# A change to a kernel

A Trainium2 kernel in raw Bass. Each change is traced through the code before it is run; then its result is given, and at the end why.

## The inputs

From the reference program:

~~~python
D_MODEL = 1024
BATCH = 1
SEQ = 256
DEPTH = 1
DEC_BATCH = 8
DEC_SEQ = 16
PAST_LEN = 512
CHUNK = 64
Q_BLOCK = 128
TOK_BLOCK = 128
EPS = 1e-6
H_A = 8
KVH_A = 2
GRP_A = H_A // KVH_A
DH_A = 64
H_IDX = 8
D_IDX = 64
TOPK_MAX = 256
H_B = 4
DK_B = 64
DV_B = 128
ROT_BASE = 10000.0
W_A = H_A * DH_A
W_B = H_B * DV_B
D_MIX = W_A + W_B
SPLIT_SIZES = (H_A * DH_A, KVH_A * DH_A, KVH_A * DH_A, H_IDX * D_IDX, D_IDX, H_IDX,
               H_B * DK_B, H_B * DK_B, H_B * DV_B, W_B)
D_IN = H_A * DH_A + 2 * KVH_A * DH_A + H_IDX * D_IDX + D_IDX + H_IDX + 2 * H_B * DK_B + H_B * DV_B + W_B
N_KEYS = 128
N_EXPERTS = N_KEYS * N_KEYS
PEER_HEADS = 8
PEER_TOPK = 16
D_PKEY = 256
D_PHALF = D_PKEY // 2
kernel_name = 'hybrid_dsa_retention_peer_stream_step'
_drawn_inputs = setup_inputs
def setup_inputs(seed: int = 0) -> dict:
    key = jax.random.key(seed)
    ks = jax.random.split(key, 16)
    def nrm(k, shape, s):
        return jax.random.normal(k, shape, jnp.float32) * s
    return {
        'x_prompt': nrm(ks[0], (BATCH, SEQ, D_MODEL), 1.0),
        'x_sample': nrm(ks[1], (DEC_BATCH, DEC_SEQ, D_MODEL), 1.0),
        'cache_attn_k': nrm(ks[2], (DEPTH, DEC_BATCH, PAST_LEN, KVH_A, DH_A), 1.0),
        'cache_attn_v': nrm(ks[3], (DEPTH, DEC_BATCH, PAST_LEN, KVH_A, DH_A), 1.0),
        'cache_idx_k': nrm(ks[4], (DEPTH, DEC_BATCH, PAST_LEN, D_IDX), 1.0),
        'state_retention': nrm(ks[5], (DEPTH, DEC_BATCH, H_B, DK_B, DV_B), 0.5),
        'ln1_g': 1.0 + nrm(ks[6], (DEPTH, D_MODEL), 0.02),
        'w_in': nrm(ks[7], (DEPTH, D_MODEL, D_IN), D_MODEL ** -0.5),
        'w_out': nrm(ks[8], (DEPTH, D_MIX, D_MODEL), D_MIX ** -0.5),
        'ln2_g': 1.0 + nrm(ks[9], (DEPTH, D_MODEL), 0.02),
        'peer_w_query': nrm(ks[10], (DEPTH, D_MODEL, PEER_HEADS * D_PKEY), D_MODEL ** -0.5),
        'peer_keys1': nrm(ks[11], (DEPTH, N_KEYS, D_PHALF), D_PHALF ** -0.5),
        'peer_keys2': nrm(ks[12], (DEPTH, N_KEYS, D_PHALF), D_PHALF ** -0.5),
        'peer_u': nrm(ks[13], (DEPTH, N_EXPERTS, D_MODEL), D_MODEL ** -0.5),
        'peer_v': nrm(ks[14], (DEPTH, N_EXPERTS, D_MODEL), PEER_HEADS ** -0.5),
        'ln_final_g': 1.0 + nrm(ks[15], (D_MODEL,), 0.02),
    }
def setup_inputs(seed=0):
    import zlib
    import numpy as np
    out = dict(_drawn_inputs(seed))
    spreads = {}
    factors = {}
    for name, (base, spread) in spreads.items():
        noise = np.random.default_rng([zlib.crc32(name.encode()), seed]).standard_normal(out[name].shape)
        drawn = base * np.exp(spread * noise) if base else spread * noise
        out[name] = jnp.asarray(drawn.astype(out[name].dtype))
    for name, factor in factors.items():
        out[name] = (out[name] * factor).astype(out[name].dtype)
    return out
~~~

## The kernel

This version passes the check below. Parts that the changes do not touch are left out, as marked.

~~~python
from contextlib import ExitStack
import numpy as np
import concourse.bass as bass
from concourse import mybir
F32 = mybir.dt.float32
BF16 = mybir.dt.bfloat16
U32 = mybir.dt.uint32
ALU = mybir.AluOpType
ACT = mybir.ActivationFunctionType
AX = mybir.AxisListType
P = 128
D = 1024
KC = D // P
TILES = 3
NTOK = TILES * P
STREAMS, STEPS, PAST = 8, 16, 512
HA, KVH, GRP, DH = 8, 2, 4, 64
HI = 8
HB, DK, DV = 4, 64, 128
# ... lines 20 to 23 left out
HP, KP, NK = 8, 16, 128
UNITS = TILES * HP
G = 8
RING = 2
EPS = 1e-6
# ... lines 29 to 32 left out
def constants():
# ... lines 34 to 51 left out
    half = (t // STEPS % 2)[None, :] == (t[:, None] // DK)
# ... lines 53 to 64 left out
def build(nc, a, o):
    with ExitStack() as ctx:
        def sb(name, shape, dt=F32):
            return ctx.enter_context(nc.sbuf_tensor(name, shape, dt))
        def sem(name):
            return ctx.enter_context(nc.semaphore(name))
# ... lines 71 to 85 left out
        sumsq, ms, rstd = sb("sumsq", [P, 9]), sb("ms", [P, 9]), sb("rstd", [P, 9])
# ... lines 87 to 91 left out
        below, gsum, rgsum, euler = sb("below", [P, KP]), sb("gsum", [P, 1]), sb("rgsum", [P, 1]), sb("euler", [P, 1])
# ... lines 93 to 97 left out
        ps = ctx.enter_context(nc.psum_tensor("ps", [P, 8, 512], F32))
        psf = ps[:, :, :].rearrange("p b n -> p (b n)")
# ... lines 100 to 102 left out
        def at(region, off, n):
            return region[:, off:off + n]
# ... lines 105 to 108 left out
        B = wtf[:, SLOT:3 * SLOT]
# ... lines 110 to 139 left out
        g2b = at(keep, 0, D)
# ... lines 141 to 145 left out
        relu1 = at(B, 5888, 1024).rearrange("p (b n) -> p b n", b=2)
# ... lines 147 to 180 left out
        qzb = at(B, 3712, D).rearrange("p (b k g t) -> p b k g t", b=STREAMS, k=KVH, g=GRP)
# ... lines 182 to 185 left out
        h2 = at(work, 0, D)
        h2r = [masks[:, :].rearrange("p (j n) -> p j n", j=2), at(B, 0, 2 * D).rearrange("p (j n) -> p j n", j=2)]
        h2T = at(work, 1024, D).rearrange("p (c t) -> p c t", c=KC)
# ... lines 189 to 192 left out
        hot = at(work, 2688, 512).rearrange("p (e k r) -> p e k r", e=2, k=KP)
        diag = at(work, 3200, G * 64).rearrange("p (s n) -> p s n", s=G)
        spread = at(work, 3712, 2 * 2 * KP).rearrange("p (j e k) -> p j e k", j=2, e=2)
        flat = at(work, 3776, 2 * KP).rearrange("p (e k) -> p e k", e=2)
# ... lines 197 to 199 left out
        best = at(work, 4032, KP)
        besti = at(work, 4048, KP).bitcast(U32)
        rank = at(work, 4064, 32).bitcast(U32).rearrange("p (e k) -> p e k", e=2)
        rankf = at(work, 4096, 32).rearrange("p (e k) -> p e k", e=2)
# ... lines 204 to 209 stand in the diff
            if k == 0:
                return slot(at(rowf, SLOT, SLOT))
            return slot(wt[:, 0 if k < 7 else k - 4, :])
# ... lines 213 to 216 left out
        w_in = {n: sem("w_" + n) for n in ("kv", "qi", "qa", "vb", "qkb", "gb", "out0", "out1", "out2", "out3")}
        q_in = [sem(f"q_in{i}") for i in range(4)]
        x_in = [sem(f"x_in{t}") for t in range(TILES)]
        x_again = [sem(f"x_again{t}") for t in range(TILES)]
        g1_in, ident_in, small_in, keys_in = (sem(n) for n in ("g1_in", "ident_in", "small_in", "keys_in"))
        cs_again, dm_again, s0_in, ret_in, gf_in = (sem(n) for n in ("cs_again", "dm_again", "s0_in", "ret_in", "gf_in"))
        cki_in = [sem(f"cki_in{i}") for i in range(4)]
        ckv_in = [sem(f"ckv_in{i}") for i in range(4)]
        dup_ps, h2r_set, h2r_in = sem("dup_ps"), sem("h2r_set"), sem("h2r_in")
# ... lines 226 to 231 stand in the diff
        vb_ps, vb_sb, qk_ps, rotated, gb_ps, gb_sb = (sem(n) for n in ("vb_ps", "vb_sb", "qk_ps", "rotated", "gb_ps", "gb_sb"))
        kt_ps, kt_sb, w_ps, wz_zero, wz_set = (sem(n) for n in ("kt_ps", "kt_sb", "w_ps", "wz_zero", "wz_set"))
        dots, relued, summed, scored, biased = (sem(n) for n in ("dots", "relued", "summed", "scored", "biased"))
        sc_ps, smax, expd, pscaled, pt_ps, pt_sb, pv_ps, pv_sb = (sem(n) for n in (
            "sc_ps", "smax", "expd", "pscaled", "pt_ps", "pt_sb", "pv_ps", "pv_sb"))
        rt_ps, rt_sb, s_ps, s_masked, kdec = (sem(n) for n in ("rt_ps", "rt_sb", "s_ps", "s_masked", "kdec"))
        o_ps, o_norm, o_var, o_rstd, sp_ps, sp_sb, ss_ps, ss_sb = (sem(n) for n in (
            "o_ps", "o_norm", "o_var", "o_rstd", "sp_ps", "sp_sb", "ss_ps", "ss_sb"))
        q_twice, qz_zero, qz_set, qz_used, kz_set = (sem(n) for n in ("q_twice", "qz_zero", "qz_set", "qz_used", "kz_set"))
        qzb_zero, qzb_set, sel_set = sem("qzb_zero"), sem("qzb_set"), sem("sel_set")
        mt_ps, mt_sb, wout = sem("mt_ps"), sem("mt_sb"), sem("wout")
        h2t_ps, h2t_act, h2t_dve = sem("h2t_ps"), sem("h2t_act"), sem("h2t_dve")
        q_ps, q_sb, sc2_ps, topped, best_set, gexp, chosen, spread_ps, picked = (sem(n) for n in (
            "q_ps", "q_sb", "sc2_ps", "topped", "best_set", "gexp", "chosen", "spread_ps", "picked"))
        dotted, gelued, weighed, diagd, acc, y_init, y_read, y_out = (sem(n) for n in (
            "dotted", "gelued", "weighed", "diagd", "acc", "y_init", "y_read", "y_out"))
        landed = [sem(f"landed{s}") for s in range(G)]
        chain = sem("dve_chain")
# ... lines 250 to 252 left out
        H2_STAT, Y_STAT = (3, 4, 6), (5, 7, 8)
        ATT2 = 154
        Y_BANK = (6, 6, 0)
        Q_LOADS = (0, 1, 2, 3, 2, 1, 0, 1, 2, 3)
# ... lines 257 to 263 stand in the diff
            return q_at(u) + (3 if u == 2 else 5 if u in HURRIED else 11)
        def scores_at(u):
            return {2: 10, 3: 24, 4: 34, 16: 232, 17: 248}.get(u, 16 * u - 34)
# ... lines 267 to 273 stand in the diff
        def spread_psum(u):
            return ps[:, 5 if u else 4, 256:320]
        def own(u):
            return slice(u % RING * KP, (u % RING + 1) * KP)
        class Clock:
            now = -1
            def until(self, n):
                while self.now < n:
                    yield
# ... lines 283 to 288 left out
        def _(sp):
            sp.dma_start(x[:, 0, :], a["x"][0]).then_inc(x_in[0], 16)
            sp.dma_start(g1b, a["ln1_g"].partition_broadcast(P)).then_inc(g1_in, 16)
# ... lines 292 to 303 left out
            sp.dma_start(g2b, a["ln2_g"].partition_broadcast(P)).then_inc(keys_in, 16)
            for e in range(2):
                sp.dma_start(at(rowf, (2 + e) * SLOT, SLOT), a[f"w_out{e}"]).then_inc(w_in[f"out{e}"], 16)
            def load_q(k):
                if k == 1:
                    sp.wait_ge(qa_ps, 3)
                elif 0 < k < 7:
                    sp.wait_ge(q_ps, [u for u in range(UNITS) if q_load(u) < k][-1] + 1)
                dst = wt[:, 0 if k < 7 else k - 4, :] if k else at(rowf, SLOT, SLOT)
                sp.dma_start(dst, a[f"w_q{Q_LOADS[k]}"]).then_inc(q_in[max(0, k - 6)], 16)
            load_q(0)
            sp.wait_ge(kv_sb, TILES)
            for t in range(TILES):
                for k, (c0, c1) in enumerate(((0, P), (P, 2 * P), (2 * P, 2 * P + DH))):
                    sp.dma_start(o["kv"][t][k], kvnat[t][:, c0:c1]).then_inc(kv_out, 16)
            sp.wait_ge(hready, TILES + 1)
            for q in range(2):
                for j in range(2):
                    sp.dma_start(h2r[0][64 * q:64 * q + 64, j, :], h2[64 * j:64 * j + 64, :]).then_inc(h2r_in, 16)
            load_q(1)
# ... lines 324 to 327 left out
            load_q(2)
# ... lines 329 to 331 left out
            load_q(3)
# ... lines 333 to 345 left out
            load_q(4)
# ... lines 347 to 353 left out
            load_q(5)
            sp.wait_ge(mt_ps, TILES)
            load_ckv(2)
            load_ckv(3)
            for b in range(4, STREAMS):
                sp.wait_ge(pv_ps, ATT[2] + b - 3)
                load_ckv(b)
                if b == 4:
                    load_q(6)
            sp.wait_ge(pv_ps, ATT[2] + STREAMS)
# ... lines 364 to 379 stand in the diff
            sp.wait_ge(y_done, 16 * 4)
        @block.gpsimd
        def _(pool):
            def take_rstd(n):
                pool.wait_ge(msd, n + 1)
                pool.tensor_tensor(rstd[:, n:n + 1], ms[:, n:n + 1], half4[:, 0:1], ALU.pow).then_inc(rsd, 1)
# ... lines 386 to 391 left out
            for n in range(TILES):
                take_rstd(n)
            pool.wait_ge(kv_ps, TILES)
# ... lines 395 to 398 left out
            take_rstd(H2_STAT[0])
            def gate_exp(u):
                pool.wait_ge(best_set, u + 1)
                pool.tensor_tensor(ebest[:, u % 2, :], euler[:, 0:1].broadcast_to([P, KP]), below[:], ALU.pow).then_inc(gexp, 1)
            gate_exp(0)
            gates_after = {gate_after(u): u for u in range(1, UNITS)}
            def gather(n):
                s = n % G
                if n % KP == 0:
                    pool.wait_ge(picked, n // KP + 1)
# ... lines 409 to 412 left out
                if n >= G:
                    pool.wait_ge(acc, (n - G) // 2 + 1)
                pool.indirect_dma_start(row[s], None, a["uv"], bass.IndirectOffsetOnAxis(
                    ap=ids[:, own(n // KP).start + n % KP:own(n // KP).start + n % KP + 1], axis=0)).then_inc(landed[s], 16)
            for n in range(UNITS * KP):
# ... lines 418 to 425 left out
                if n == 81:
                    take_rstd(H2_STAT[1])
# ... lines 428 to 432 left out
                if n == 140:
                    take_rstd(Y_STAT[0])
                if n == 142:
                    pool.wait_ge(ss_ps, 1)
# ... lines 437 to 442 stand in the diff
        @block.tensor
        def _(pe):
            def mm(out, lhsT, rhs, start=True, stop=True):
                return nc.tensor.matmul(out, lhsT, rhs, start=start, stop=stop)
# ... lines 447 to 450 left out
            def norm_t(t):
                pe.wait_ge(hready, t + 1)
# ... lines 453 to 470 left out
            def index_queries(t, bank, j0, j1):
                for j in range(j0, j1):
                    for c in range(KC):
                        last = mm(ps[:, bank, j * P:(j + 1) * P], w_qi[:, c, j * P:(j + 1) * P], hT(t, c), c == 0, c == KC - 1)
                if j1 == 4:
                    last.then_inc(qi_ps, 1)
# ... lines 477 to 497 left out
            pe.wait_ge(kv_sb, TILES)
# ... lines 499 to 513 left out
            for b in range(2):
                pe.wait_ge(relued, b + 1)
# ... lines 516 to 542 left out
            for j in range(8):
                last = tr(psf[:, j * P:(j + 1) * P], prob0[:, j, :])
# ... lines 545 to 579 left out
                for c in range(4, KC):
                    out_part(0, e, c)
            def later_qa(j):
# ... lines 583 to 589 stand in the diff
                last.then_inc(dots, 1)
            def sums_1(b):
                pe.wait_ge(relued, DOTS[1] + b + 1)
                for g in range(2):
                    i = 2 * b + g
                    last = mm(ps[:, 3, 0:256], wz[:, i * P:(i + 1) * P], relu1[:, b % 2, g * 256:(g + 1) * 256], i == 0, i == 7)
                last.then_inc(summed, 1)
            def twice(t, i, bank):
                j, e = divmod(i, 2)
                r = slice(64 * j, 64 * j + 64)
                mm(ps[:, bank, :], pair[r, :], h2[r, e * 512:(e + 1) * 512]).then_inc(dup_ps, 1)
            SCORES1 = ((1, 2), (0, 3))
            def scores_1(c):
# ... lines 603 to 608 left out
                for g in range(2):
                    for k in range(KVH):
                        r = slice(64 * k, 64 * k + 64)
# ... lines 612 to 618 stand in the diff
                if t == 2:
                    pe.wait_ge(pv_sb, ATT[2] + STREAMS)
                for c in range(KC):
                    last = tr(ps[:, 3 * (c // 4), (c % 4) * P:(c % 4 + 1) * P], h2[:, c * P:(c + 1) * P])
                last.then_inc(h2t_ps, 1)
            def query_part(u, part):
                t, h = divmod(u, HP)
# ... lines 626 to 639 left out
                for c in (c0, c0 + 1):
                    last = mm(q_psum[:, e * P:(e + 1) * P], w_q(q_load(u))[:, c, col:col + P], h2T[:, c, :], c == 0, c == KC - 1)
                if part == 7:
                    last.then_inc(q_ps, 1)
            def query(u):
                for part in range(8):
                    query_part(u, part)
            def query_scores(u):
                if u == 0:
                    pe.wait_ge(keys_in, 32)
                if u >= 1:
                    pe.wait_ge(topped, u)
                if u >= 2:
                    pe.wait_ge(picked, u if u - 1 in AHEAD else u - 1)
                pe.wait_ge(q_sb, u + 1)
                for e in range(2):
                    last = mm(sc_psum[:, e * P:(e + 1) * P], qT[:, u % 2, e, :], keysT[:, e, :])
                last.then_inc(sc2_ps, 1)
            def spread_out(u):
                pe.wait_ge(chosen, u + 1)
                if u == 0:
                    pe.wait_ge(q_sb, 1)
                elif u not in AHEAD:
                    pe.wait_ge(topped, min(u + 2, UNITS))
                mm(spread_psum(u), pair[:], spread.rearrange("p j e k -> p (j e k)")).then_inc(spread_ps, 1)
            def y_start(t):
                if t == 1:
                    pe.wait_ge(y_read, 1)
                if t == 2:
                    pe.wait_ge(h2r_set, 8)
                pe.wait_ge(x1_done, 2 * t + 2)
                for e in range(2):
                    last = mm(ps[:, Y_BANK[t] + e, :], ident[:], x[:, t, e * 512:(e + 1) * 512], True, False)
                last.then_inc(y_init, 1)
# ... lines 674 to 703 stand in the diff
            pe.wait_ge(qi_sb, 3)
            y_start(0)
            add_experts(0)
# ... lines 707 to 714 left out
            def next_queries():
                for u in range(2, UNITS):
                    yield from until(q_at(u))
                    for part in range(8):
                        query_part(u, part)
                        if part == 7 or part == 3 and u > 3 or part % 2 and u not in HURRIED:
                            yield
            def next_scores():
                for u in range(2, UNITS):
                    yield from until(scores_at(u))
                    query_scores(u)
            def next_spreads():
                for u in range(1, UNITS):
                    yield from until(spread_at(u))
                    spread_out(u)
            PROJECTIONS = ((14, "qkb", 1, 3), (24, "vb", 1, 3), (30, "vb", 2, 2),
                           (36, "gb", 1, 3), (42, "qkb", 2, 2), (48, "gb", 2, 3))
            def projections():
                for start, name, t, bank in PROJECTIONS:
# ... lines 734 to 745 left out
                    if start == 48:
                        pe.wait_ge(gb_sb, 2)
# ... lines 748 to 812 left out
            def retention_2():
                pe.wait_ge(q_twice, 2)
                pe.wait_ge(scored, 3)
                pe.wait_ge(h2r_set, 4)
# ... lines 817 to 859 left out
            def own_sums_2():
                pe.wait_ge(cached, 1)
                for b in range(2):
                    pe.wait_ge(relued, OWN + b + 1)
# ... lines 864 to 866 left out
            def dots_2(b):
                if b == 0:
                    pe.wait_ge(mt_sb, 2)
                    pe.wait_ge(gb_sb, 3)
                if b >= 2:
                    pe.wait_ge(relued, CACHE + b - 1)
# ... lines 873 to 875 left out
            def sums_2(b):
                if b == 0:
                    pe.wait_ge(wz_set, 3)
                pe.wait_ge(relued, CACHE + b + 1)
# ... lines 880 to 919 left out
            def twice_1():
                for i in range(4):
                    yield from until(84 + 4 * i)
                    pe.wait_ge(x1_done, 4)
                    if i > 0:
                        pe.wait_ge(h2r_set, i)
# ... lines 926 to 949 left out
            def later_background():
# ... lines 951 to 977 left out
                twice(2, 0, 0)
                twice(2, 1, 1)
# ... lines 980 to 985 stand in the diff
                    y_start(n // (HP * KP))
                if n > 4:
                    add_experts(n, n % (HP * KP) == HP * KP - 2)
                clock.tick(n, *gens)
        @block.scalar
        def _(act):
            def A(*args, **kw):
                return nc.scalar.activation(*args, **kw)
            def copy(out, in_):
                return A(out, in_, ACT.Copy)
            def bank4(bank):
                return ps[:, bank, :].rearrange("p (c t) -> p c t", c=4)
            def first_square(t):
                act.wait_ge(x_in[t], 16)
                A(hnat[:, t % 2, :], x[:, t, :], ACT.Square, accum_out=sumsq[:, t:t + 1]).then_inc(sqd, 1)
            def first_take(t):
                act.wait_ge(ht_ps, t + 1)
                dst = hT12[:, 0:4, (t - 1) * P:t * P] if t else hT0[:, 0:4, :]
                copy(dst, bank4(2 * (t % 2))).then_inc(ht_act, 1)
# ... lines 1005 to 1010 left out
            for t in range(TILES):
                act.wait_ge(kv_ps, t + 1)
                copy(kvnat[t], ps[:, 6 + t % 2, 0:NKV]).then_inc(kv_sb, 1)
            def index_queries(t, dst, bank):
                act.wait_ge(qi_ps, t + 1)
                for e in range(2):
                    ins = copy(dst[:, :, e::2, :].rearrange("p g j t -> p j g t"),
                               ps[64 * e:64 * e + 64, bank, :].rearrange("p (j g t) -> p j g t", j=4, g=8))
                return ins
            index_queries(0, qiT0[0:64, :, :, :], 4).then_inc(qi_sb, 1)
            for b in range(2):
                act.wait_ge(dots, b + 1)
                A(relu0[:, b * 512:(b + 1) * 512], ps[:, b, :], ACT.Relu).then_inc(relued, 1)
            act.wait_ge(qa_ps, 1)
            copy(qaT0, ps[:, 7, :].rearrange("p (g t) -> p g t", g=GRP)).then_inc(qa_sb, 1)
            act.wait_ge(rt_ps, 1)
            copy(qT0, ps[:, 2, 0:256].rearrange("p (s t) -> p s t", s=2))
            copy(kT0, ps[:, 2, 256:512].rearrange("p (s t) -> p s t", s=2)).then_inc(rt_sb, 1)
            act.wait_ge(smax, 1)
            for j in range(8):
                ins = A(prob0[:, j, :], ps[:, j // 4, j % 4 * P:(j % 4 + 1) * P], ACT.Exp,
                        bias=negmax[:, j:j + 1], scale=DH ** -0.5, accum_out=esum[:, j:j + 1])
            ins.then_inc(expd, 1)
            act.wait_ge(vb_ps, 1)
            copy(vb0, ps[:, 6, :]).then_inc(vb_sb, 1)
            act.wait_ge(pt_ps, 1)
            copy(probT0, psf[:, 0:8 * P]).then_inc(pt_sb, 1)
            act.wait_ge(pv_ps, 1)
            copy(mixT0[:, 0:4, :], bank4(5)).then_inc(pv_sb, 1)
            act.wait_ge(gb_ps, 1)
            A(gs0, ps[:, 7, :], ACT.Silu).then_inc(gb_sb, 1)
            act.wait_ge(mt_ps, 1)
            copy(mixT0[:, 4:8, :], bank4(3)).then_inc(mt_sb, 1)
            def square(n, src, scratch):
                A(scratch, src, ACT.Square, accum_out=sumsq[:, n:n + 1]).then_inc(sqd, 1)
            def h2_take(t):
                act.wait_ge(h2t_ps, t + 1)
                if t > 0:
                    act.wait_ge(q_ps, t * HP)
                copy(h2T[:, 0:4, :], bank4(0)).then_inc(h2t_act, 1)
            def take_q(u):
                act.wait_ge(q_ps, u + 1)
                if u >= 2:
                    act.wait_ge(sc2_ps, u - 1)
                copy(qT[:, u % 2, :, :], q_psum.rearrange("p (e t) -> p e t", e=2)).then_inc(q_sb, 1)
            def later_qi():
                index_queries(2, qiT2[64:128, :, :, :], 7)
                for e in range(2):
                    ins = copy(qiT2[0:64, 0::2, e::2, :].rearrange("p g j t -> p j g t"),
                               ps[64 * e:64 * e + 64, 7, :].rearrange("p (j g t) -> p j g t", j=4, g=8)[:, :, 0::2, :])
                ins.then_inc(qi_sb, 1)
            def relu_1(b):
# ... lines 1063 to 1069 stand in the diff
            def later_qa(b):
                act.wait_ge(qa_ps, b + 2)
                for t in range(2):
                    ins = copy(qaT[t + 1][:, 2 * b:2 * b + 2, :],
                               ps[:, 3 * b, :].rearrange("p (j t s) -> p t j s", j=2, t=2)[:, t, :, :])
                ins.then_inc(qa_sb, 1)
            def exps_1(c):
                act.wait_ge(smax, ATT[1] + c + 1)
                banks = ((1, 2), (0, 3))[c]
                for j in range(4):
                    ins = A(prob1[:, c, j, :], ps[:, banks[j // 2], j % 2 * 256:(j % 2 + 1) * 256], ACT.Exp,
# ... lines 1081 to 1090 stand in the diff
            relu_1(3)
            later_qi()
            take_q(1)
            clock = Clock()
            until = clock.until
            def weigh(n):
                s = n % G
                act.wait_ge(dotted, n + 1)
                A(zact[:, s:s + 1], zdot[:, s:s + 1], ACT.Gelu).then_inc(gelued, 1)
                act.wait_ge(gelued, n + 1)
                g = own(n // KP).start + n % KP
                A(wgt[:, s:s + 1], zact[:, s:s + 1], ACT.Copy, scale=gates[:, g:g + 1]).then_inc(weighed, 1)
                act.wait_ge(weighed, n + 1)
                A(diag[:, s, :], pair[:, 0:64], ACT.Copy, scale=wgt[:, s:s + 1]).then_inc(diagd, 1)
            def next_queries():
                for u in range(2, UNITS):
                    yield from until(take_at(u))
                    take_q(u)
            def natural():
                for start, dst, t, bank, s, done, func in ((33, vb, 1, 3, vb_ps, vb_sb, ACT.Copy), (39, vb, 2, 2, vb_ps, vb_sb, ACT.Copy),
                                                           (45, gs, 1, 3, gb_ps, gb_sb, ACT.Silu), (57, gs, 2, 3, gb_ps, gb_sb, ACT.Silu)):
                    yield from until(start)
                    act.wait_ge(s, t + 1)
                    A(dst[t], ps[:, bank, :], func).then_inc(done, 1)
            def prob_t1(c):
                for half, bank in enumerate((1, 2) if c == 0 else (0, 2)):
                    act.wait_ge(pt_ps, PT[1] + 2 * c + half + 1)
                    copy(probT1[:, half, :, :], bank4(bank)).then_inc(pt_sb, 1)
            def values_1(c):
                act.wait_ge(pv_ps, ATT[1] + c + 1)
                copy(mixT[:, 2 * c:2 * c + 2, :], ps[:, 1 + c, 0:256].rearrange("p (g t) -> p g t", g=2)).then_inc(pv_sb, 1)
            def mix_take(t):
                act.wait_ge(mt_ps, t + 1)
                copy(mixT[:, 4:8, :], bank4(0)).then_inc(mt_sb, 1)
            def own_relu_2(b):
                act.wait_ge(dots, OWN + b + 1)
                act.wait_ge(summed, CACHE + STREAMS)
                A(relu2[:, b, :], ps[:, 3 * b, :], ACT.Relu).then_inc(relued, 1)
            def relu_2(b):
# ... lines 1130 to 1132 left out
                A(relu2[:, b % 2, :], ps[:, 3 * (b % 2), :], ACT.Relu).then_inc(relued, 1)
            def exp_2(b):
# ... lines 1135 to 1137 left out
                A(prob2[:, b % 2, :], psf[:, 0:640], ACT.Exp, bias=negmax[:, 0:1], scale=DH ** -0.5,
                  accum_out=esum[:, 0:1]).then_inc(expd, 1)
            def prob_t2(b):
# ... lines 1141 to 1143 left out
                copy(probT2, psf[:, 1024:1024 + 640]).then_inc(pt_sb, 1)
# ... lines 1145 to 1151 left out
            def background():
# ... lines 1153 to 1164 left out
                copy(rT1, bank4(0)).then_inc(rt_sb, 1)
# ... lines 1166 to 1183 left out
                copy(score2[:, 0:512], ps[:, 2, :]).then_inc(cached, 1)
# ... lines 1185 to 1195 left out
                for b in range(2):
                    copy(rotq2[:, :, b, :, :], rot[2][:, 0:HB, :, :]).then_inc(q_twice, 1)
                yield from until(105)
                act.wait_ge(rt_ps, 3)
                copy(qTd, bank4(0)).then_inc(rt_sb, 1)
                act.wait_ge(rt_ps, 4)
                copy(kTs, ps[:, 1, 0:256].rearrange("p (s t) -> p s t", s=2)).then_inc(rt_sb, 1)
# ... lines 1203 to 1205 left out
                for q in range(4):
                    for e in range(2):
                        for h in range(HB):
                            col = (2 + 2 * q + e) * HB + h
                            ins = A(kz[q][:, h, e, :], rot[2][:, HB + h, :, :].rearrange("p e d -> p (e d)"), ACT.Copy,
                                    scale=kd[:, col:col + 1])
# ... lines 1212 to 1216 left out
                for h in range(HB):
                    A(s0[:, :, h, :], ps[:, 0:4, h * P:(h + 1) * P], ACT.Copy, scale=float(np.exp(STEPS * LG[h]))).then_inc(ss_sb, 1)
# ... lines 1219 to 1224 left out
                for k in range(KVH):
                    r = slice(64 * k, 64 * k + 64)
                    copy(qzb[r, :, k, :, :], qaT[2][r, :, :].rearrange("p g (b t) -> p b g t", b=STREAMS)).then_inc(qzb_set, 1)
                    yield
                copy(selb, ident_bf[:].rearrange("p (b a t) -> p b a t", b=STREAMS, a=1).broadcast_to(
# ... lines 1230 to 1242 left out
                square(H2_STAT[2], x[:, 2, :], h2)
                yield from until(ATT2 + 69)
                h2_take(2)
# ... lines 1246 to 1251 stand in the diff
            def y_square(t):
                act.wait_ge(y_read, t + 1)
                square(Y_STAT[t], x[:, t, :], h2r[t % 2][:, 0, :])
# ... lines 1255 to 1261 left out
            for n in range(UNITS * KP):
                t = n // (HP * KP)
                if n > 5:
                    weigh(n)
                if n == t * HP * KP + 1 and t > 0:
                    y_take(t - 1)
# ... lines 1268 to 1275 stand in the diff
            count = {}
            def then(ins, s=chain):
                key = s.name
                count[key] = count.get(key, 0) + 1
                ins.then_inc(s, 1)
                dve.wait_ge(s, count[key])
            def bank4(bank):
                return ps[:, bank, :].rearrange("p (c t) -> p c t", c=4)
            def mean_square(n):
                dve.wait_ge(sqd, n + 1)
                then(V.tensor_scalar(ms[:, n:n + 1], sumsq[:, n:n + 1], 1.0 / D, EPS, ALU.mult, ALU.add), msd)
            def normed(out, n, t, gain, s):
                dve.wait_ge(rsd, n + 1)
                then(V.scalar_tensor_tensor(out, x[:, t, :], rstd[:, n:n + 1], gain, ALU.mult, ALU.mult), s)
            def set_weights(dst, c0=0, bank=2):
                then(V.tensor_tensor(
                    dst.rearrange("p (g s) -> p g s", s=144)[:, :, 0:STEPS],
                    ps[:, bank, c0:c0 + P].rearrange("p (g s) -> p g s", g=8),
                    m16[:].rearrange("p (a s) -> p a s", a=1).broadcast_to([P, 8, STEPS]), ALU.mult), wz_set)
# ... lines 1295 to 1302 left out
            def set_bias(bias, score):
                then(V.tensor_scalar(bias, score, -3.36e38, OFF, ALU.is_gt, ALU.mult), biased)
            def row_max(step, src, c, w):
# ... lines 1306 to 1312 left out
                then(V.tensor_scalar(negmax[:, c:c + w], rowmax[:, c:c + w], -(DH ** -0.5), None, ALU.mult), smax)
            def scale_probs(step, prob, c, w):
# ... lines 1315 to 1317 left out
                then(V.tensor_tensor(prob, prob, resum[:, c:c + w].rearrange("p (j a) -> p j a", a=1).broadcast_to(shape), ALU.mult), pscaled)
# ... lines 1319 to 1346 left out
            def o_normed(t, bank):
# ... lines 1348 to 1352 left out
                dve.wait_ge(gb_sb, t + 1)
                then(V.tensor_tensor(mixnat[t], mixnat[t], gs[t], ALU.mult), o_norm)
            def add_mix(t, e):
                dve.wait_ge(wout, 2 * t + e + 1)
                if t > 0:
                    dve.wait_ge(x_again[t], 16)
                half = x[:, t, e * 512:(e + 1) * 512]
                then(V.tensor_tensor(half, ps[:, (4 + e, 1, 1 + e)[t], :], half, ALU.add), x1_done)
            def h2_take(t):
                dve.wait_ge(h2t_ps, t + 1)
                if t > 0:
                    dve.wait_ge(q_ps, t * HP)
                then(V.tensor_copy(h2T[:, 4:8, :], bank4(3)), h2t_dve)
# ... lines 1366 to 1388 left out
            def top16_pairs(u):
                then(V.tensor_copy(topf, topi))
                c4 = cand.rearrange("p (i j) -> p i j", i=KP)
                then(V.tensor_tensor(c4, top[:, 0, :].rearrange("p (i a) -> p i a", a=1).broadcast_to([P, KP, KP]),
                                     top[:, 1:2, :].broadcast_to([P, KP, KP]), ALU.add))
                yield
                if u >= 1:
                    dve.wait_ge(gexp, u)
                then(V.max(out=best[:, 0:8], in_=cand))
# ... lines 1398 to 1404 stand in the diff
                yield
            def top16_ids(u):
                V.tensor_scalar(rank[:, 0, :], besti, 4, None, ALU.logical_shift_right)
# ... lines 1408 to 1410 left out
                for e in range(2):
                    ins = (V.tensor_tensor(hot[:, e, :, :], rankf[:, e, :].rearrange("p (k a) -> p k a", a=1).broadcast_to([P, KP, KP]),
                                         iota[:].rearrange("p (a r) -> p a r", a=1).broadcast_to([P, KP, KP]), ALU.is_equal))
                then(ins)
                yield
                then(V.tensor_tensor(hot, hot, topf.rearrange("p e (a r) -> p e a r", a=1).broadcast_to([P, 2, KP, KP]), ALU.mult))
                yield
                then(V.tensor_reduce(half_id, hot, AX.X, ALU.add))
                yield
                dve.wait_ge(gexp, u + 1)
                then(V.tensor_reduce(gsum[:], ebest[:, u % 2, :], AX.X, ALU.add))
                then(V.reciprocal(rgsum[:], gsum[:]))
                V.tensor_scalar(flat[:, 1, :], ebest[:, u % 2, :], rgsum[:], None, ALU.mult)
                then(V.scalar_tensor_tensor(flat[:, 0, :], half_id[:, 0, :], float(NK), half_id[:, 1, :], ALU.mult, ALU.add))
                yield
                for j in range(2):
                    ins = V.tensor_scalar(spread[:, j, :, :], flat, side[:, j:j + 1], None, ALU.mult)
                then(ins, chosen)
            def spread_take(u):
                dve.wait_ge(spread_ps, u + 1)
                for q in range(2):
                    r = slice(64 * q, 64 * q + 64)
# ... lines 1433 to 1443 left out
            def first_norm(t):
                mean_square(t)
                if t == 0:
                    dve.wait_ge(g1_in, 16)
                normed(hnat[:, t % 2, :], t, t, g1b, hready)
# ... lines 1449 to 1473 left out
            then(V.tensor_tensor(score0, ps[:, 3, 0:P], bar[:, 0:P], ALU.add), scored)
# ... lines 1475 to 1482 left out
            for e in range(2):
                ins = V.tensor_tensor(am0[:, e::2, :], ps[:, 3 + e, 0:2 * P].rearrange("p (h i) -> p h i", h=2),
                                      dmask_a[:, e::2, 0:P], ALU.mult)
            then(ins, s_masked)
            decayed(kdn0, 0)
# ... lines 1488 to 1502 stand in the diff
            then(V.tensor_copy(score1[:, 0:P], ps[:, 3, 0:P]))
            then(V.tensor_tensor(score1[:, P:2 * P], ps[:, 3, P:2 * P], bar[:, 0:P], ALU.add), scored)
# ... lines 1505 to 1510 left out
            def next_top16():
                yield from until(3)
                for i, _ in enumerate(top16(1)):
                    if i % 4 == 3:
                        yield
# ... lines 1516 to 1526 stand in the diff
                row_max(1, [ps[:, b, :].rearrange("p (j n) -> p j n", j=2) for b in (1, 2)], 0, 4)
                yield from until(10)
# ... lines 1529 to 1533 left out
            def retention_1():
# ... lines 1535 to 1540 left out
                for e in range(2):
                    ins = V.tensor_tensor(am1[:, e::2, :], ps[:, e, :].rearrange("p (h i) -> p h i", h=2),
                                          dmask_b[:, e::2, :], ALU.mult)
# ... lines 1544 to 1559 left out
                add_mix(1, 0)
                yield from until(72)
                add_mix(1, 1)
                yield from until(75)
                mean_square(H2_STAT[1])
                yield from until(78)
                normed(h2, H2_STAT[1], 1, g2b, hready)
                yield from until(82)
                h2_take(1)
# ... lines 1569 to 1595 left out
            def index_2():
                yield from until(92)
                dve.wait_ge(summed, OWN + 2)
                then(V.tensor_tensor(own2, ps[:, 2, 0:P], bar[:, P:2 * P], ALU.add), scored)
# ... lines 1600 to 1609 left out
                then(V.tensor_scalar(own2[:, 0:STEPS], score2[:, 512:528], -3.36e38, OFF, ALU.is_gt, ALU.mult))
                then(V.tensor_tensor(bias2[:, 512:640].rearrange("p (b t) -> p b t", b=STREAMS),
                                     own2[:, 0:STEPS].rearrange("p (b t) -> p b t", b=1).broadcast_to([P, STREAMS, STEPS]),
                                     bar[:, P:2 * P].rearrange("p (b t) -> p b t", b=STREAMS), ALU.add))
                set_bias(bias2[:, 0:512], score2[:, 0:512])
            def attend_2():
                for b in range(STREAMS):
                    yield from until(ATT2 + 4 + 6 * b)
                    row_max(ATT[2] + b, [psf[:, 0:640].rearrange("p (j n) -> p j n", j=1)], 0, 1)
# ... lines 1619 to 1621 left out
                add_mix(2, 0)
                yield from until(ATT2 + 60)
                add_mix(2, 1)
                yield from until(ATT2 + 63)
                mean_square(H2_STAT[2])
                yield from until(ATT2 + 65)
                normed(h2, H2_STAT[2], 2, g2b, hready)
                yield from until(ATT2 + 69)
                h2_take(2)
# ... lines 1631 to 1633 left out
                yield from until(101)
                yield from retention_2()
                yield from attend_2()
# ... lines 1637 to 1648 stand in the diff
                t, s = n // (HP * KP), n % G
                if n == 0:
                    dve.wait_ge(h2r_in, 16 * 4)
                elif n % (HP * KP) == 0:
                    dve.wait_ge(h2r_set, 4 * t)
                dve.wait_ge(landed[s], (n // G + 1) * 16)
# ... lines 1655 to 1666 stand in the diff
    from concourse.bass_utils import run_bass_kernel_spmd
    def chunked(w):
        return w.reshape(KC, P, -1).transpose(1, 0, 2).reshape(P, -1)
# ... lines 1670 to 1676 left out
    rows_out = np.concatenate([qcols, np.arange(HA * DH, D)])
    arrays = {
        "x": np.concatenate([np.asarray(x_prompt).reshape(2, P, D), np.asarray(x_sample).reshape(1, P, D)]),
        "ln1_g": np.asarray(ln1_g)[0], "ln2_g": np.asarray(ln2_g)[0], "ln_final_g": np.asarray(ln_final_g),
# ... lines 1681 to 1700 left out
    shapes = {"y": (TILES, P, D), "k": (TILES, P, P), "v": (TILES, P, P), "ki": (TILES, P, DH),
              "state_p": (P, 2, DV), "state_s": (2, DK, 4, HB, DV)}
    outs = {k: nc.dram_tensor(f"out_{k}", s, F32, kind="ExternalOutput").ap() for k, s in shapes.items()}
    outs["kv"] = [[outs["k"][t], outs["v"][t], outs["ki"][t]] for t in range(TILES)]
# ... lines 1705 to 1714 left out
~~~

## The check

Each version is built for the chip and then run in the instruction-level simulator with its race detector on. The run must end, and the outputs must be finite and agree with the reference within bounds. A version can fail by a data race, a semaphore race, a deadlock, NaN or inf, wrong values, a read of memory that it has not written, or a refusal by the build. The simulator fills memory that was never written with NaN and refuses most reads of bytes that still belong to an earlier tile.

## Change 1, to the kernel above

~~~diff
--- before.py
+++ after.py
@@ -204,6 +204,7 @@
         half_id = at(work, 3840, 32).rearrange("p (e k) -> p e k", e=2)
         ebest = at(work, 3808, 2 * KP).rearrange("p (b k) -> p b k", b=2)
         gfb = g2b
+        ones = at(B, 3712, P)[0:1, :]
         def slot(region):
             return region.rearrange("p (c n) -> p c n", c=KC)
         def w_q(k):
@@ -226,6 +227,9 @@
         blank, warmed, half_set = sem("blank"), sem("warmed"), sem("half_set")
         kv_out, sp_out, ss_out, y_done = sem("kv_out"), sem("sp_out"), sem("ss_out"), sem("y_done")
         sqd, msd, rsd, hready, x1_done = (sem(n) for n in ("squares", "mean_square", "rstd", "h_ready", "x1_done"))
+        gained = sem("x_gained")
+        y_half, y_last, half_sqd = sem("y_half"), sem("y_last"), sem("half_sqd")
+        ones_set, gf_ps, gf_set = sem("ones_set"), sem("gf_ps"), sem("gf_set")
         cached = sem("cache_scores")
         ht_ps, ht_act, ht_dve = sem("ht_ps"), sem("ht_act"), sem("ht_dve")
         kv_ps, kv_sb, qi_ps, qi_sb, qa_ps, qa_sb = (sem(n) for n in ("kv_ps", "kv_sb", "qi_ps", "qi_sb", "qa_ps", "qa_sb"))
@@ -257,7 +261,7 @@
         def q_load(u):
             t, h = divmod(u, HP)
             return (0, 3, 6)[t] + h // 2
-        AHEAD, HURRIED, FAST = (1, 2, 15, 16), (2, 3, 8, 16), (2, 3, 16)
+        AHEAD, HURRIED, FAST = (1, 2, 15, 16), (2, 3, 8, 16), (2, 3, 16, 17, 18)
         def q_at(u):
             return {2: 8, 3: 10, 4: 20, 8: 88, 16: 224, 17: 230}.get(u, 16 * u - 48)
         def take_at(u):
@@ -267,7 +271,7 @@
         def top16_at(u):
             return scores_at(u) + 3
         def gate_after(u):
-            return top16_at(u) + (9 if u in FAST else 10 if u == 17 else 13) if u > 1 else 9
+            return top16_at(u) + (9 if u in FAST else 13) if u > 1 else 11
         def spread_at(u):
             return {1: 6, 2: 22, 15: 228, 16: 244}.get(u, 16 * u - 10)
         q_psum, sc_psum = ps[:, 4, 0:256], ps[:, 5, 0:256]
@@ -364,16 +368,19 @@
             sp.dma_start(x[:, 2, :], a["x"][2]).then_inc(x_again[2], 16)
             load_q(7)
             sp.wait_ge(hready, 2 * TILES)
-            sp.dma_start(gfb, a["ln_final_g"].partition_broadcast(P)).then_inc(gf_in, 16)
+            sp.dma_start(gfb[0:1, :], a["ln_final_g"].partition_broadcast(1)).then_inc(gf_in, 16)
             sp.wait_ge(wout, 2 * TILES)
             load_q(8)
+            load_q(9)
             sp.wait_ge(y_out, 1)
             sp.dma_start(o["y"][0], x[:, 0, :]).then_inc(y_done, 16)
-            load_q(9)
             sp.wait_ge(y_out, 2)
             sp.dma_start(o["y"][1], x[:, 1, :]).then_inc(y_done, 16)
             for e in range(2):
-                sp.wait_ge(y_out, 3 + e)
+                if e == 0:
+                    sp.wait_ge(y_out, 3)
+                else:
+                    sp.wait_ge(y_last, 1)
                 sp.dma_start(o["y"][2][:, e * 512:(e + 1) * 512], x[:, 2, e * 512:(e + 1) * 512]).then_inc(y_done, 16)
             sp.wait_ge(sp_out, 16)
             sp.wait_ge(ss_out, 16)
@@ -437,6 +444,7 @@
                     pool.memset(qzb, 0.0).then_inc(qzb_zero, 1)
                 if n == 223:
                     take_rstd(H2_STAT[2])
+                    pool.memset(ones, 1.0).then_inc(ones_set, 1)
                 if n == 268:
                     take_rstd(Y_STAT[1])
             take_rstd(Y_STAT[2])
@@ -583,7 +591,7 @@
                 last = flipped(ps[:, 3 * (j // 2), j % 2 * 256:(j % 2 + 1) * 256], w_qa, j, hT12)
                 if j % 2:
                     last.then_inc(qa_ps, 1)
-            DOTS1 = (1, 2, 7, 0)
+            DOTS1 = (1, 2, 0, 1)
             def dots_1(b):
                 for g in range(2):
                     last = mm(ps[:, DOTS1[b], g * 256:(g + 1) * 256], qiT1[0:DH, 2 * b + g, :, :], kiw[0:DH, :])
@@ -612,7 +620,11 @@
                         last = mm(ps[:, SCORES1[c][k], g * 256:(g + 1) * 256], qaT[1][r, 2 * c + g, :], kaT01[r, :], False, g == 1)
                 last.then_inc(sc_ps, 1)
             def h2_t(t):
-                pe.wait_ge(hready, TILES + t + 1)
+                if t == 0:
+                    pe.wait_ge(gained, 2)
+                    pe.wait_ge(sqd, H2_STAT[0] + 1)
+                else:
+                    pe.wait_ge(hready, TILES + t + 1)
                 if t == 1:
                     pe.wait_ge(gb_sb, 3)
                     pe.wait_ge(mt_sb, 2)
@@ -674,30 +686,34 @@
             def add_experts(n, stop=False):
                 pe.wait_ge(diagd, n + 2)
                 for e in range(2):
+                    if e == 1 and n == UNITS * KP - 2:
+                        last.then_inc(y_half, 1)
                     for j in range(2):
                         s = (n + j) % G
                         last = mm(ps[64 * j:64 * j + 64, Y_BANK[n // (HP * KP)] + e, :], diag[:, s, :], row[s][:, D + e * 512:D + (e + 1) * 512], False, stop)
                 last.then_inc(acc, 1)
             mm(ps[:, 2, 0:P], e8[64:64 + HI, :], kiw[64:64 + HI, P:2 * P]).then_inc(w_ps, 1)
-            index_queries(1, 6, 0, 3)
+            index_queries(1, 6, 0, 1)
             h2_t(0)
+            index_queries(1, 6, 1, 2)
+            query(0)
+            index_queries(1, 6, 2, 3)
+            query_scores(0)
             index_queries(1, 6, 3, 4)
-            query(0)
+            pe.wait_ge(gb_sb, 1)
+            index_queries(2, 7, 0, 1)
             pe.wait_ge(qi_sb, 2)
             pe.wait_ge(wz_set, 2)
             dots_1(0)
             dots_1(1)
-            query_scores(0)
-            pe.wait_ge(gb_sb, 1)
             dots_1(2)
+            sums_1(0)
             dots_1(3)
-            sums_1(0)
             sums_1(1)
+            spread_out(0)
             sums_1(2)
             sums_1(3)
-            index_queries(2, 7, 0, 2)
-            spread_out(0)
-            index_queries(2, 7, 2, 4)
+            index_queries(2, 7, 1, 4)
             query(1)
             later_qa(0)
             query_scores(1)
@@ -980,6 +996,13 @@
                 yield
                 twice(2, 2, 2)
                 twice(2, 3, 3)
+                yield from until(242)
+                pe.wait_ge(h2r_set, 8)
+                pe.wait_ge(ones_set, 1)
+                pe.wait_ge(gf_in, 16)
+                for e in range(2):
+                    last = mm(ps[:, 2 + e, :], ones, gfb[0:1, e * 512:(e + 1) * 512])
+                last.then_inc(gf_ps, 1)
             gens = (next_spreads(), next_scores(), next_queries(), background(), later_background(), index_2(), twice_1(), projections())
             for n in range(0, UNITS * KP, 2):
                 if n > 0 and n % (HP * KP) == 0:
@@ -1063,7 +1086,7 @@
                 act.wait_ge(dots, DOTS[1] + b + 1)
                 if b >= 2:
                     act.wait_ge(summed, DOTS[1] + b - 1)
-                A(relu1[:, b % 2, :], ps[:, (1, 2, 7, 0)[b], :], ACT.Relu).then_inc(relued, 1)
+                A(relu1[:, b % 2, :], ps[:, (1, 2, 0, 1)[b], :], ACT.Relu).then_inc(relued, 1)
             def twice(t, i, bank):
                 act.wait_ge(dup_ps, 4 * t + i - 3)
                 copy(h2r[t % 2][:, i // 2, i % 2 * 512:(i % 2 + 1) * 512], ps[:, bank, :]).then_inc(h2r_set, 1)
@@ -1081,10 +1104,10 @@
                             bias=negmax[:, 4 * c + j:4 * c + j + 1], scale=DH ** -0.5, accum_out=esum[:, 4 * c + j:4 * c + j + 1])
                 ins.then_inc(expd, 1)
             act.wait_ge(x1_done, 2)
-            square(H2_STAT[0], x[:, 0, :], h2)
+            square(H2_STAT[0], x[:, 0, :], h2T.rearrange("p c t -> p (c t)"))
             h2_take(0)
+            take_q(0)
             index_queries(1, qiT1[0:64, :, :, :], 6).then_inc(qi_sb, 1)
-            take_q(0)
             relu_1(0)
             relu_1(1)
             relu_1(2)
@@ -1246,6 +1269,9 @@
                 for i in range(4):
                     yield from until(ATT2 + 78 + i)
                     twice(2, i, i)
+                yield from until(247)
+                act.wait_ge(gf_ps, 1)
+                copy(gfb, psf[:, 1024:2048]).then_inc(gf_set, 1)
             def y_take(t):
                 act.wait_ge(acc, (t + 1) * HP * KP // 2)
                 copy(x[:, t, :], psf[:, 6 * 512:8 * 512]).then_inc(y_read, 1)
@@ -1268,8 +1294,14 @@
                 clock.tick(n, *gens)
                 if n == t * HP * KP + 3 and t > 0:
                     y_square(t - 1)
+            act.wait_ge(y_half, 1)
+            A(h2r[0][:, 1, 0:512], ps[:, 0, :], ACT.Square, scale=D ** -0.5, accum_out=sumsq[:, 0:1]).then_inc(half_sqd, 1)
             act.wait_ge(acc, UNITS * KP // 2)
-            square(Y_STAT[2], psf[:, 0:D], h2r[0][:, 0, :])
+            A(h2r[0][:, 1, 512:D], ps[:, 1, :], ACT.Square, scale=D ** -0.5,
+              accum_out=sumsq[:, Y_STAT[2]:Y_STAT[2] + 1]).then_inc(sqd, 1)
+            act.wait_ge(rsd, Y_STAT[2] + 1)
+            act.wait_ge(gained, 4)
+            A(x[:, 2, 512:D], x[:, 2, 512:D], ACT.Copy, scale=rstd[:, Y_STAT[2]:Y_STAT[2] + 1]).then_inc(y_last, 1)
         @block.vector
         def _(dve):
             V = nc.vector
@@ -1398,7 +1430,11 @@
                 then(V.match_replace(out=cand2, in_to_replace=best[:, 0:8], in_values=cand, imm_value=TAKEN))
                 yield
                 then(V.max(out=best[:, 8:16], in_=cand2))
-                then(V.tensor_scalar(below[:], best, best[:, 0:1], None, ALU.subtract), best_set)
+                if u < HP:
+                    then(V.tensor_scalar(below[:], best, best[:, 0:1], rstd[:, H2_STAT[0]:H2_STAT[0] + 1],
+                                         ALU.subtract, ALU.mult), best_set)
+                else:
+                    then(V.tensor_scalar(below[:], best, best[:, 0:1], None, ALU.subtract), best_set)
                 yield
                 V.max_index(besti[:, 0:8], best[:, 0:8], cand)
                 then(V.max_index(besti[:, 8:16], best[:, 8:16], cand2))
@@ -1488,15 +1524,18 @@
             dve.wait_ge(o_ps, 1)
             o_stats(0, 2)
             o_normed(0, 2)
-            add_mix(0, 0)
-            add_mix(0, 1)
             dve.wait_ge(keys_in, 32)
+            for e in range(2):
+                add_mix(0, e)
+                half = slice(e * 512, (e + 1) * 512)
+                then(V.tensor_tensor(h2[:, half], x[:, 0, half], g2b[:, half], ALU.mult), gained)
+            h2_take(0)
             mean_square(H2_STAT[0])
-            normed(h2, H2_STAT[0], 0, g2b, hready)
+            dve.wait_ge(rsd, H2_STAT[0] + 1)
+            then(V.tensor_scalar(h2, h2, rstd[:, H2_STAT[0]:H2_STAT[0] + 1], None, ALU.mult), hready)
             dve.wait_ge(w_ps, 2)
             dve.wait_ge(wz_zero, 2)
             set_weights(wz)
-            h2_take(0)
             whole(top16(0))
             spread_take(0)
             dve.wait_ge(summed, CACHE)
@@ -1516,11 +1555,11 @@
                 for u in range(2, UNITS):
                     yield from until(top16_at(u))
                     for i, _ in enumerate(top16(u)):
-                        if u not in FAST + (17,) or u in FAST and i % 2 or u == 17 and i % 3:
+                        if u not in FAST or i % 2:
                             yield
             def next_spreads():
                 for u in range(1, UNITS):
-                    yield from until(spread_at(u) + (4 if u in (1, 17) else 3))
+                    yield from until(spread_at(u) + (3 if u > 1 else 4))
                     spread_take(u)
             def attention_1():
                 yield from until(8)
@@ -1637,12 +1676,12 @@
             def finals():
                 yield from until(134)
                 mean_square(Y_STAT[0])
-                yield from until(230)
-                dve.wait_ge(gf_in, 16)
-                normed(x[:, 0, :], Y_STAT[0], 0, gfb, y_out)
                 yield from until(262)
                 mean_square(Y_STAT[1])
-                yield from until(272)
+                yield from until(276)
+                dve.wait_ge(gf_set, 1)
+                normed(x[:, 0, :], Y_STAT[0], 0, gfb, y_out)
+                yield from until(282)
                 normed(x[:, 1, :], Y_STAT[1], 1, gfb, y_out)
             gens = (next_spreads(), next_top16(), background(), index_2(), finals())
             for n in range(UNITS * KP):
@@ -1655,12 +1694,14 @@
                 V.tensor_tensor_reduce(row[s][:, 0:D], row[s][:, 0:D], h2r[t % 2][:, n % 2, :], 1.0, 0.0, ALU.mult, ALU.add,
                                        zdot[:, s:s + 1]).then_inc(dotted, 1)
                 clock.tick(n, *gens)
-            mean_square(Y_STAT[2])
+            dve.wait_ge(half_sqd, 1)
+            then(V.tensor_tensor(x[:, 2, 0:512], ps[:, 0, :], gfb[:, 0:512], ALU.mult), gained)
+            dve.wait_ge(sqd, Y_STAT[2] + 1)
+            then(V.tensor_scalar(ms[:, Y_STAT[2]:Y_STAT[2] + 1], sumsq[:, 0:1], sumsq[:, Y_STAT[2]:Y_STAT[2] + 1], EPS,
+                                 ALU.add, ALU.add), msd)
+            then(V.tensor_tensor(x[:, 2, 512:D], ps[:, 1, :], gfb[:, 512:D], ALU.mult), gained)
             dve.wait_ge(rsd, Y_STAT[2] + 1)
-            dve.wait_ge(acc, UNITS * KP // 2)
-            for e in range(2):
-                then(V.scalar_tensor_tensor(x[:, 2, e * 512:(e + 1) * 512], ps[:, e, :], rstd[:, Y_STAT[2]:Y_STAT[2] + 1],
-                                            gfb[:, e * 512:(e + 1) * 512], ALU.mult, ALU.mult), y_out)
+            then(V.tensor_scalar(x[:, 2, 0:512], x[:, 2, 0:512], rstd[:, Y_STAT[2]:Y_STAT[2] + 1], None, ALU.mult), y_out)
 def kernel(x_prompt, x_sample, cache_attn_k, cache_attn_v, cache_idx_k, state_retention, ln1_g, w_in, w_out, ln2_g,
            peer_w_query, peer_keys1, peer_keys2, peer_u, peer_v, ln_final_g):
     import concourse.bacc as bacc
~~~

### Trace

1. Hunks in order.
   - `ones` aliases row 0 of B 3712..3839, inside the range of `qzb`.
   - Seven semaphores are added.
   - `FAST` gains 17 and 18. `gate_after` changes for units 1, 17 and 18.
   - SP loads `gfb[0:1]` only, moves `load_q(9)` up, and waits on `y_last` for the last half.
   - Pool memsets `ones` at n=223.
   - `DOTS1` and `relu_1` use banks 1, 2, 0, 1.
   - `h2_t(0)` waits on `gained` and `sqd`. `add_experts` posts `y_half`. The PE prologue is reordered.
   - PE broadcasts the final gain into banks 2 and 3 at 242. ACT copies it to `gfb` at 247.
   - ACT uses `h2T` as Square scratch and moves `take_q(0)` up. The tail is split into halves.
   - DVE writes raw `x*g2` to `h2`, folds rstd into `below` for u < 8, and changes the timings and the tail.

2. Tile 0 values. PE transposes the raw `h2`, so q and the scores are too large by 1/rstd, a positive factor per token. Order and indices are unchanged by it. `below` becomes (best - best0) * rstd for u = 0..7, which is the old exponent. Units 8 and above use `h2` from `normed`. `h2r[0]` is filled by SP after `hready` 4, which DVE posts only after scaling `h2`, so the dot products use normalised data.

3. Can DVE scale `h2` while PE still transposes it? DVE runs `h2_take(0)` first, with `dve.wait_ge(h2t_ps, t + 1)`. The wait on the last transpose closes it. PE in turn reads both halves only after `gained` 2.

4. `h2T` as scratch: ACT Square posts `sqd` 4. PE waits `sqd, H2_STAT[0] + 1` = 4 before the transposes, and both takes wait for `h2t_ps`. The write-write order on ACT and towards DVE is carried by semaphores. `h2[:, 0:512]` is now written after `wout` 1 rather than 2. The other users of `work` 0..511 at that time are in left-out lines, so that overlap cannot be settled here.

5. Cycle in the prologue? PE: transposes, index j=1, `query(0)`, j=2, `query_scores(0)` (waits `q_sb` 1), j=3 (`qi_ps` 2). ACT: Square, `h2_take(0)`, `take_q(0)` (`q_sb` 1), then the index take waiting for `qi_ps` 2. The moved `take_q(0)` matches PE's order. DVE: takes `h2T`, waits `rsd` 4 from Pool, scales, sets `wz` and enters `top16(0)`. Nothing there waits for PE's dots.

6. Banks.
   - `query(0)` writes bank 4 and the scores write bank 5. Both `add_mix` reads ended before `gained` 2.
   - `index_queries(2,7,0,1)` follows `gb_sb` 1, the Silu read of bank 7. No dots use bank 7 now, so j=0 survives until j=1..3. Their start flags clear bits, not the finished data, as the Trainium skill's PSUM page states.
   - dots 0, 1 and 2 use banks 1, 2 and 0. Bank 2 was read before `wz_set` 2, and bank 0 by ACT before `qi_sb` 2.
   - dots 3 reuses bank 1. `sums_1(0)` before it waits `relued` DOTS[1]+1, the read of that bank.
   - `relu_1(2)` waits for summed +1, already issued, and `relu_1(3)` for +2. `sums_1(1)` needs only the second relu. No cycle.

7. `spread_out(0)` before `sums_1(2)` waits `chosen` 1. DVE needs `sc2_ps` 1 and `gexp` 1, both independent of the sums. It writes bank 4 columns 256..319 after `q_sb` 1. The sums group lives in bank 3, so its bits are safe.

8. Gates. Unit 1: gate 11 needs acc up to (11-8)//2+1 = 2, hence rows 0..3. DVE's `top16(1)` starts after row 3 at tick 3. PE's `spread_out(1)` comes at 6, after `add_experts(6)`, and Pool's need of acc 2 is met earlier. Unit 17: top at 251, gate 260, needing acc 127, rows up to 253. Two pieces run per tick, so the gate wait falls later than 253 if a few pieces precede the pairs.

9. Unit 18: top 257, gate 266. Could it overwrite `spread` before PE's `spread_out(17)` at 262 has read it? `spread_take(17)` is at 265 and is first in `gens`. The printed part of `top16` has eight yields. The count in front of it is left out.
   - With eight in front and no other yield left out there are 17 pieces. Unit 17's last piece falls at 251+8 = 259, unit 18 starts there, and its last piece is at 267, after the wait for `spread_ps` 18.
   - With six in front, unit 17 ends at 258 and unit 18 at 265, still after `next_spreads` in that tick.
   - With five, and no other yield left out, the write would fall at 263, unordered. `spread_at(2)` = 22 against top 13 fits about eight. The margin rests on unseen yields.

10. Unit 17's PE spread waits `topped` 19. `query_scores(18)` at 254 waits `topped` 18 and `picked` 17, the latter taken at 247. DVE posts topped 19 without needing PE beyond 254, and blocks on `spread_ps` only at 265. No cycle.

11. `ones`: Pool writes it after `take_rstd(H2_STAT[2])`, so after DVE's statistic, `add_mix(2,1)` and `wout` 6. PE has finished with `qzb`. `h2r[1]` is B 0..2047, and B is slots 1 and 2, which `load_q` does not touch. PE waits `ones_set` and `gf_in` 16. The matmul has K=1, M=128, N=512, one bank each, both operands on partition 0. That is legal, and 1.0 times the gain reproduces it.

12. Banks 2 and 3 at PE 242: `h2r_set` 8 says ACT has read the `twice` copies there, at 232..235. ACT waits `gf_ps` at 247, and PE needs only diagd 244 for `add_experts(242)`. ACT overwrites `gfb`, the last `g2b` read having preceded the DMA by `hready` 6. DVE waits `gf_set` at 276, before the first use.

13. SP: `load_q(9)` writes slot 5 after `wout` 6, the same guard as slot 4, with its own `q_in[3]`. Tenants of slot 5 that outlive `wout` 6 could only be in left-out lines. SP then waits `y_out` 1 and 2 (ticks 276 and 282), `y_out` 3 and `y_last` 1. `y_done` still reaches 64.

14. Tail. At n=382, `last` on entering e=1 is the final bank 0 matmul, so `y_half` marks bank 0 complete. ACT overwrites `h2r[0][:, 1, 0:512]`. PE had waited diagd 384, which follows dotted 384, so every DVE read is done. ACT reads bank 0 while PE writes bank 1: different banks. DVE reads bank 0 after `half_sqd` and bank 1 after `sqd` 9, so the two readers never share a bank.

15. Values: Square with scale 1/32 sums to half the mean each, and DVE adds both plus EPS, giving `msd` 9. `sumsq[:, 0:1]` was last read by `mean_square(0)`. `gained` counts 2 early and 2 here, and ACT waits 4 and `rsd` 9 before scaling the upper half. DVE scales the lower half. `x[:, 2]` was read by `y_start(2)`, before `y_half` on PE.

16. Weighing. No certain fault appears. The riskiest new access is unit 18 rewriting `spread`; with six or more leading yields `dve.wait_ge(spread_ps, u + 1)` closes it. Next come the early `h2` half and slot 5, both resting on unseen aliases. If it fails, a data race is the likeliest form. The forecast is a pass.

Verdict before the run: it passes the check (chance of passing: 75 in 100).

### Result

The version passed the check.

## Why change 1 passed

A near version failed with a data race:

~~~text
PsumBankConflict: PSUM bank conflict (core 0): Activation READ(ps) and the earlier DVE READ(ps) both use PSUM bank 0, partitions 0-31, and nothing orders them: the earlier instruction is DVE instruction #1862 and engine Activation is only synchronized with DVE instructions through #1861.
Prior Instruction I-9800 : DVE TensorTensor wait:S[y_half]>=1 out=[dt.float32@x_set+2048:[[3072, 128], [1, 512]]] in=[dt.float32@ps_set:[[4096, 128], [1, 512]], dt.float32@keep_set:[[2048, 128], [1, 512]]] op=AluOpType.mult  update:S[x_gained]++1
[cut]
~~~

From that version to this one:

~~~diff
--- before.py
+++ after.py
@@ -229,5 +229,5 @@
         sqd, msd, rsd, hready, x1_done = (sem(n) for n in ("squares", "mean_square", "rstd", "h_ready", "x1_done"))
         gained = sem("x_gained")
-        y_half, y_last = sem("y_half"), sem("y_last")
+        y_half, y_last, half_sqd = sem("y_half"), sem("y_last"), sem("half_sqd")
         ones_set, gf_ps, gf_set = sem("ones_set"), sem("gf_ps"), sem("gf_set")
         cached = sem("cache_scores")
@@ -1296,5 +1296,5 @@
                     y_square(t - 1)
             act.wait_ge(y_half, 1)
-            A(h2r[0][:, 1, 0:512], ps[:, 0, :], ACT.Square, scale=D ** -0.5, accum_out=sumsq[:, 0:1])
+            A(h2r[0][:, 1, 0:512], ps[:, 0, :], ACT.Square, scale=D ** -0.5, accum_out=sumsq[:, 0:1]).then_inc(half_sqd, 1)
             act.wait_ge(acc, UNITS * KP // 2)
             A(h2r[0][:, 1, 512:D], ps[:, 1, :], ACT.Square, scale=D ** -0.5,
@@ -1695,13 +1695,10 @@
                                        zdot[:, s:s + 1]).then_inc(dotted, 1)
                 clock.tick(n, *gens)
-            for e in range(2):
-                if e == 0:
-                    dve.wait_ge(y_half, 1)
-                else:
-                    dve.wait_ge(acc, UNITS * KP // 2)
-                then(V.tensor_tensor(x[:, 2, e * 512:(e + 1) * 512], ps[:, e, :], gfb[:, e * 512:(e + 1) * 512], ALU.mult), gained)
+            dve.wait_ge(half_sqd, 1)
+            then(V.tensor_tensor(x[:, 2, 0:512], ps[:, 0, :], gfb[:, 0:512], ALU.mult), gained)
             dve.wait_ge(sqd, Y_STAT[2] + 1)
             then(V.tensor_scalar(ms[:, Y_STAT[2]:Y_STAT[2] + 1], sumsq[:, 0:1], sumsq[:, Y_STAT[2]:Y_STAT[2] + 1], EPS,
                                  ALU.add, ALU.add), msd)
+            then(V.tensor_tensor(x[:, 2, 512:D], ps[:, 1, :], gfb[:, 512:D], ALU.mult), gained)
             dve.wait_ge(rsd, Y_STAT[2] + 1)
             then(V.tensor_scalar(x[:, 2, 0:512], x[:, 2, 0:512], rstd[:, Y_STAT[2]:Y_STAT[2] + 1], None, ALU.mult), y_out)
~~~

The easiest place to break was the tail, where ACT and DVE both read the last expert sums in `ps` banks 0 and 1.

In the near version ACT's Square of `ps[:, 0, :]` and DVE's `tensor_tensor` on the same bank both waited only for `y_half`, so nothing ordered the two readers. The message names that pair: DVE TensorTensor with `wait:S[y_half]>=1` and an Activation READ of bank 0, partitions 0-31.

Here the Square carries `.then_inc(half_sqd, 1)` and DVE starts with `dve.wait_ge(half_sqd, 1)`. The bank 1 product likewise comes after `dve.wait_ge(sqd, Y_STAT[2] + 1)`, which the second Square posts. DVE may read bank 0 while ACT reads bank 1, which are different banks.

The deciding rule is in the message and in the Trainium skill's PSUM page: two engines on one bank and quadrant collide, read against read included. On trn2 that page reports error 1004 and mostly wrong data for the colliding readers. The near version was not run on a chip.

The values survive because `below` is multiplied by `rstd` for `u < HP`, and `h2` is normalised before `hready` 4.

The trace in hindsight. Step 14 decided it: `half_sqd` and `sqd` 9 keep the two readers off one bank, the pair of the near version's message.

Step 8 holds in "acc up to (11-8)//2+1 = 2, hence rows 0..3". `gate_after(1)` = 11, and gather 11 waits for acc (11-8)//2+1 = 2, which covers rows 0..3. `add_experts(n)` waits `diagd, n + 2`, so PE's `spread_out(1)` at 6 comes after rows 0..7.

Step 9 left open the number of yields in front of the printed part of `top16`, and steps 4 and 13 rested on left-out aliases. The pass shows no fault there in the simulated run; the exact yield count stays unprinted.

To carry over. When a final reduction is split so that ACT and DVE both read the same PSUM bank, check that one reader's completion semaphore gates the other, since a shared wait on the producer does not order two readers.
